# A change to a kernel

A Trainium2 kernel in Tile for eight cores. Each change is traced through the code before it is run; then its result is given, and at the end why.

## The inputs

From the reference program:

~~~python
D_MODEL = 2048
BATCH = 1
SEQ = 256
DEPTH = 2
CHUNK = 64
Q_BLOCK = 128
ROPE_THETA = 10000.0
EPS = 1e-6
NEG = -1e30
D_MIX = D_MODEL
D_FF = 4 * D_MODEL
A_HEADS = 4
A_DQK = D_MIX // 16
A_DV = 2 * A_DQK
A_WIDTH = A_HEADS * A_DV
B_GROUPS = 4
B_CH = D_MIX // 16
B_WIDTH = B_GROUPS * B_CH
B_BLOCK = 128
C_HEADS = 4
C_DH = D_MIX // 16
C_WIDTH = C_HEADS * C_DH
IDX_HEADS = 8
IDX_DH = D_MIX // 32
TOPK_MAX = 256
IN_SIZES = (
    A_HEADS * 2 * A_DQK,
    A_HEADS * 2 * A_DQK,
    A_HEADS * A_DV,
    B_WIDTH,
    B_WIDTH,
    C_WIDTH,
    C_WIDTH,
    C_WIDTH,
    IDX_HEADS * IDX_DH,
    IDX_DH,
    IDX_HEADS,
)
N_IN = sum(IN_SIZES)
kernel_name = "hybrid_diffattn_gmlp_dsa_trunk"
_drawn_inputs = setup_float32
def setup_float32(seed: int = 0) -> dict:
    key = jax.random.key(0)
    ks = jax.random.split(key, 17)
    def nrm(k, shape, s):
        return jax.random.normal(k, shape, jnp.float32) * s
    L = DEPTH
    return {
        "x": nrm(ks[0], (BATCH, SEQ, D_MODEL), 1.0),
        "c": nrm(ks[1], (BATCH, D_MODEL), 1.0),
        "w_mod": nrm(ks[2], (L, D_MODEL, 6 * D_MODEL), 0.5 * D_MODEL ** -0.5),
        "b_mod": nrm(ks[3], (L, 6 * D_MODEL), 0.01),
        "w_in": nrm(ks[4], (L, D_MODEL, N_IN), D_MODEL ** -0.5),
        "w_out": nrm(ks[5], (L, D_MIX, D_MODEL), D_MIX ** -0.5),
        "a_qnorm": 1.0 + nrm(ks[6], (L, A_DQK), 0.05),
        "a_knorm": 1.0 + nrm(ks[7], (L, A_DQK), 0.05),
        "a_lambda": nrm(ks[8], (L, 4, A_DQK), 0.1),
        "a_subln": 1.0 + nrm(ks[9], (L, A_DV), 0.05),
        "b_vnorm": 1.0 + nrm(ks[10], (L, B_WIDTH), 0.05),
        "b_ws": nrm(ks[11], (L, B_GROUPS, B_BLOCK, B_BLOCK), B_BLOCK ** -0.5),
        "b_bias": 1.0 + nrm(ks[12], (L, B_GROUPS, B_BLOCK), 0.1),
        "c_qnorm": 1.0 + nrm(ks[13], (L, C_DH), 0.05),
        "c_knorm": 1.0 + nrm(ks[14], (L, C_DH), 0.05),
        "w_ff1": nrm(ks[15], (L, D_MODEL, D_FF), D_MODEL ** -0.5),
        "w_ff2": nrm(ks[16], (L, D_FF, D_MODEL), D_FF ** -0.5),
    }
def setup_float32(seed=0):
    import zlib
    import numpy as np
    out = dict(_drawn_inputs(seed))
    spreads = {}
    factors = {'a_qnorm': 8.0,
     'a_knorm': 8.0,
     'a_subln': 4.952,
     'b_vnorm': 8.0,
     'b_bias': 3.747,
     'c_qnorm': 8.0,
     'c_knorm': 8.0}
    for name, (base, spread) in spreads.items():
        noise = np.random.default_rng([zlib.crc32(name.encode()), seed]).standard_normal(out[name].shape)
        drawn = base * np.exp(spread * noise) if base else spread * noise
        out[name] = __import__('jax').numpy.asarray(drawn.astype(out[name].dtype))
    for name, factor in factors.items():
        out[name] = (out[name] * factor).astype(out[name].dtype)
    return out
def setup_inputs():
    return {k: jnp.asarray(v).astype(jnp.bfloat16) for k, v in setup_float32(0).items()}
~~~

## The kernel

This version passes the check below. Parts that the changes do not touch are left out, as marked.

~~~python
import math
import numpy as np
import concourse.bass as bass
import concourse.tile as tile
from concourse import mybir
BF = mybir.dt.bfloat16
H = mybir.dt.float16
F = mybir.dt.float32
AF = mybir.ActivationFunctionType
ALU = mybir.AluOpType
AX = mybir.AxisListType
EPS = 1e-6
NEG = -1e30
G = [list(range(8))]
SC = 128 ** -0.5
DEPTH = 3
NOSYNC = mybir.DependencyInfo(mybir.DependencyClass.NoSync, mybir.DependencyReason.DATA)
SYNC = mybir.DependencyInfo(mybir.DependencyClass.Sync, mybir.DependencyReason.DATA)
def input_shard_spec():
    ax = ("core_a", "core_b", "hbm")
    return {
        "x": (None, None, ax),
        "w_out": (None, None, ax),
        "w_ff1": (None, None, ax),
        "w_ff2": (None, ax, None),
    }
def _rope_half(dim):
    inv = (1.0 / (np.float32(10000.0) ** (np.arange(0, dim, 2, dtype=np.float32) / np.float32(dim)))).astype(np.float32)
    ang = (np.arange(256, dtype=np.float32)[:, None] * inv[None, :]).astype(np.float32)
    return np.cos(ang).astype(np.float32), np.sin(ang).astype(np.float32)
def kernel(tc, ins, outs):
    nc = tc.nc
    V, S, P, T = nc.vector, nc.scalar, nc.gpsimd, nc.tensor
# ... lines 34 to 38 left out
    with tc.sbuf_pool(name="const", bufs=1) as cp, tc.sbuf_pool(name="wts", bufs=9) as wp, \
# ... lines 40 to 43 left out
        def mmt(name):
            return pmm.tile([128, 512], F, name=name, tag="mm")
        def smt(name, shape=(128, 512), dt=F):
            return psm.tile(list(shape), dt, name=name, tag="sm")
        c16 = cp.tile([16, 128], BF, name="c16")
        nc.sync.dma_start(out=c16[:], in_=ins["c"][0].rearrange("(k p) -> k p", p=128))
        xs = op.tile([128, 2, 256], BF, name="xs", tag="iT")
# ... lines 51 to 54 left out
        bm = cp.tile([12, 2, 128], BF, name="bm")
        bmv = ins["b_mod"].rearrange("l (i d) -> (l i) d", d=2048)
        chain = []
        fz = cp.tile([1, 2], BF, name="fz")
        def fence(t):
            nc.sync.dma_start(out=fz[:], in_=t[0:1, 0:2])
        def wload(out, in_, depth=DEPTH):
            i = nc.sync.dma_start(out=out, in_=in_)
            chain.append(i)
            if len(chain) > depth:
                tc.add_manual_dep(i.ins, chain[-1 - depth].ins.name, SYNC)
        def by_role(A, I0, I1, D):
            with tc.If(pid < 4) as c:
                A()
            with c.Else():
                with tc.If(pid < 6) as c2:
                    with tc.If(pid < 5) as c3:
                        I0()
                    with c3.Else():
                        I1()
                with c2.Else():
                    D()
        def load_mod(l, ch):
            t = mp.tile([128, 4096], BF, name=f"wm{l}_{ch}", tag="m")
            v = t[:].rearrange("p (k e) -> p k e", k=16)
            src = ins["w_mod"][l].rearrange("(k p) n -> p k n", p=128)
            for q in range(2):
                wload(v[:, q * 8:(q + 1) * 8, :], src[:, q * 8:(q + 1) * 8, bass.ds(psp * 256 + ch * 2048, 256)])
            return v
        def load_win(l):
            ts = [wp.tile([128, 4096], BF, name=f"wi{l}_{q}", tag="w") for q in range(4)]
# ... lines 86 to 88 left out
            for q in range(4):
                rows = src[:, q * 4:(q + 1) * 4, :]
                def ld(a, g, n, c0, stride, off):
                    v = rows[:, :, c0:c0 + g * stride].rearrange("p k (g n) -> p k g n", g=g)
                    nc.sync.dma_start(out=vs[q][:, :, a:a + g * n].rearrange("p k (g n) -> p k g n", g=g), in_=v[:, :, :, bass.ds(off, n)])
                if q >= 2:
                    fence(ts[q - 2])
                with tc.If(psp < 4) as c:
                    for z in range(2):
                        v = rows[:, 2 * z:2 * z + 2, 0:3072].rearrange("p k (g n) -> p k g n", g=3)
                        for kk in range(2):
                            nc.sync.dma_start(out=vs[q][:, 2 * z + kk, 0:768].rearrange("p (g n) -> p g n", g=3), in_=v[:, kk, :, bass.ds(hd * 256, 256)])
                with c.Else():
                    with tc.If(psp < 6) as c2:
                        nc.sync.dma_start(out=vs[q][:, :, 0:584], in_=rows[:, :, 5632:6216])
                        for i in range(2):
# ... lines 105 to 114 left out
        def load_wout(l):
            t = wop.tile([128, 4096], BF, name=f"wo{l}", tag="wo")
            v = t[:].rearrange("p (k e) -> p k e", k=16)
            src = ins["w_out"][l].rearrange("(k p) n -> p k n", p=128)
            for q in range(2):
                wload(v[:, q * 8:(q + 1) * 8, :], src[:, q * 8:(q + 1) * 8, :])
            return v
        def load_ff1(l):
            src = ins["w_ff1"][l].rearrange("(k p) n -> p k n", p=128)
            vs = []
            for q in range(4):
                t = wp.tile([128, 4096], BF, name=f"f1{l}_{q}", tag="w")
                v = t[:].rearrange("p (k e) -> p k e", k=8)
                for z in range(2):
                    k0 = (q % 2) * 8 + z * 4
                    wload(v[:, z * 4:(z + 1) * 4, :], src[:, k0:k0 + 4, (q // 2) * 512:(q // 2 + 1) * 512], 2 - l)
                vs.append(v)
            return vs
        def load_ff2(l):
            src = ins["w_ff2"][l].rearrange("(k p) n -> p k n", p=128)
            vs = []
            for q in range(4):
                t = wp.tile([128, 4096], BF, name=f"f2{l}_{q}", tag="w")
                v = t[:].rearrange("p (k e) -> p k e", k=8)
                for z in range(2):
                    wload(v[:, z * 4:(z + 1) * 4, :], src[:, z * 4:(z + 1) * 4, q * 512:(q + 1) * 512], 2 - l)
                vs.append(v)
            return vs
        def load_small():
            pb = lambda a: a[(slice(None),) * len(a.shape)].partition_broadcast(128)
            def A():
                nc.sync.dma_start(out=gq[:, 0, :, :], in_=pb(ins["a_qnorm"]))
                nc.sync.dma_start(out=gq[:, 1, :, :], in_=pb(ins["a_knorm"]))
                nc.sync.dma_start(out=sub[:], in_=pb(ins["a_subln"]))
                nc.sync.dma_start(out=alam[:], in_=pb(ins["a_lambda"]))
            def B():
                nc.sync.dma_start(out=vg[:], in_=pb(ins["b_vnorm"][:, bass.ds(hd * 128, 128)]))
                nc.sync.dma_start(out=bws[:], in_=ins["b_ws"][:, bass.ds(hd, 1)].rearrange("l o i j -> i (l o) j"))
                nc.sync.dma_start(out=bbi[:], in_=pb(ins["b_bias"][:, bass.ds(hd, 1), :].rearrange("l o i -> l (o i)")))
            def D():
                nc.sync.dma_start(out=gq[:, 0, :, :], in_=pb(ins["c_qnorm"]))
                nc.sync.dma_start(out=gq[:, 1, :, :], in_=pb(ins["c_knorm"]))
            with tc.If(psp < 4) as c:
                A()
            with c.Else():
                B()
                with tc.If(psp >= 6):
                    D()
        wm, win, wo, f1, f2 = {}, {}, {}, {}, {}
        ropef = cp.tile([128, 2, 192], F, name="ropef")
        gq = cp.tile([128, 2, 2, 128], BF, name="gq")
        sub = op.tile([128, 2, 256], BF, name="sub", tag="g2")
        alam = op.tile([128, 2, 4, 128], BF, name="alam", tag="g1")
        vg = cp.tile([128, 2, 128], BF, name="vg")
        bws = cp.tile([128, 2, 128], BF, name="bws")
        bbi = cp.tile([128, 2, 128], BF, name="bbi")
        wm[0, 0], wm[0, 1] = load_mod(0, 0), load_mod(0, 1)
        nc.sync.dma_start(out=bm[:], in_=bmv[:, bass.ds(psp * 256, 256)].rearrange("q (h p) -> q h p", p=128))
        nc.scalar.dma_start(out=ropef[:], in_=tab_d[:].rearrange("(b p) e -> p b e", p=128))
        win[0] = load_win(0)
        for ch in range(2, 4):
            wm[0, ch] = load_mod(0, ch)
        wo[0] = load_wout(0)
        for ch in range(4, 6):
            wm[0, ch] = load_mod(0, ch)
        f1[0] = load_ff1(0)
        f2[0] = load_ff2(0)
        pid = nc.partition_id()
        p4, p5 = (pid + 4) & 7, (pid + 3) & 7
        onesf = cp.tile([128, 128], F, name="onesf")
        V.memset(onesf[:], 1.0)
        idf = cp.tile([128, 128], F, name="idf")
        P.memset(idf[:], 0.0)
        P.affine_select(out=idf[:], in_=idf[:], compare_op=ALU.not_equal, fill=1.0, base=0, pattern=[[-1, 128]], channel_multiplier=1)
        idb = cp.tile([128, 128], BF, name="idb")
        V.tensor_copy(idb[:], idf[:])
        idh = cp.tile([128, 128], H, name="idh")
        V.tensor_copy(idh[:], idf[:])
        sel = cp.tile([128, 128], F, name="sel")
        V.memset(sel[:], 0.0)
        V.memset(sel[:].rearrange("p (a b) -> p a b", b=32)[:, :, 0:1], 1.0)
        mkl = cp.tile([128, 128], BF, name="mkl")
        V.memset(mkl[:], 0.0)
        V.memset(mkl[0:1, 0:64], 1.0)
        mkr = cp.tile([128, 128], BF, name="mkr")
        V.memset(mkr[:], 0.0)
        V.memset(mkr[0:1, 64:128], NEG)
        epsc = cp.tile([128, 2], F, name="epsc")
        V.memset(epsc[:, 0:1], EPS)
        V.memset(epsc[:, 1:2], -2.0 * 0.7978845608028654)
        cz = cp.tile([128, 16, 32], H, name="cz")
        V.memset(cz[:], 0.0)
        shz = cp.tile([128, 16, 32], H, name="shz")
        V.memset(shz[:], 0.0)
        onesh = cp.tile([128, 128], H, name="onesh")
        V.memset(onesh[:], 1.0)
        ikz = cp.tile([128, 4, 64], H, name="ikz")
        P.memset(ikz[:], 0.0)
        mmsg = [cp.tile([128, 386 - 2 * b], H, name=f"mmsg{b}") for b in range(2)]
        msk = [cp.tile([128, 128 * (b + 1)], BF, name=f"msk{b}") for b in range(2)]
        for b in range(2):
            P.memset(mmsg[b][:], 0.0)
            P.memset(msk[b][:], 0.0)
        cf = op.tile([16, 128], F, name="cf", tag="pe")
        V.tensor_copy(cf[:], c16[:])
        ce = op.tile([16, 128], F, name="ce", tag="on")
        V.tensor_scalar(ce[:], cf[:], -1.0, 80.0, op0=ALU.mult, op1=ALU.min)
        S.activation(ce[:], ce[:], AF.Exp)
        V.tensor_scalar_add(ce[:], ce[:], 1.0)
        V.reciprocal(ce[:], ce[:])
        V.tensor_tensor(cf[:], cf[:], ce[:], op=ALU.mult)
        ch2 = op.tile([16, 2, 128], H, name="ch2", tag="scr")
# ... lines 227 to 232 left out
        bmT = cp.tile([128, 12, 2], F, name="bmT")
# ... lines 234 to 237 left out
        xT = cp.tile([128, 2, 256], F, name="xT")
# ... lines 239 to 243 left out
        modc = [cp.tile([128, 6, 2], F, name=f"modc{l}") for l in range(2)]
        osc = [cp.tile([128, 2, 2], F, name=f"osc{l}") for l in range(2)]
        def mod_mm(l, pr, wv, tag="mev"):
            ps = mmt(f"pm{l}{pr}")
            for c in range(2):
                for kt in range(16):
                    j = kt % 4
                    T.matmul(ps[32 * j:32 * j + 32, c * 256:(c + 1) * 256], lhsT=cz[:, kt, :], rhs=wv[c][:, kt, :],
                             start=(kt < 4), stop=(kt >= 12), tile_position=(0, 32 * j))
            ev = op.tile([128, 512], F, name=f"mev{l}{pr}", tag=tag)
            S.copy(ev[:], ps[:])
            return ev
        def mod_fin(l, pr, ev):
            p2 = smt(f"pm2{l}{pr}", (128, 2, 2))
            for c in range(2):
                for h in range(2):
                    T.matmul(p2[:, c, h:h + 1], lhsT=ev[:, c * 256 + h * 128:c * 256 + (h + 1) * 128], rhs=onesf[:, 0:1],
                             start=True, stop=True)
            V.tensor_tensor(modc[l][:, 2 * pr:2 * pr + 2, :], p2[:], bmT[:, l * 6 + 2 * pr:l * 6 + 2 * pr + 2, :], op=ALU.add)
            if pr == 0:
                V.tensor_scalar_add(osc[l][:, 0, :], modc[l][:, 1, :], 1.0)
            if pr == 2:
                V.tensor_scalar_add(osc[l][:, 1, :], modc[l][:, 4, :], 1.0)
        def mod_pair(l, pr, wv):
            mod_fin(l, pr, mod_mm(l, pr, wv))
        sends = []
        def in_order():
            for i in reversed(nc.cur_bb.bb.instructions):
                if "HostgenTrigger" in type(i).__name__ and i.name not in sends:
                    if sends:
                        tc.add_manual_dep(i, sends[-1], NOSYNC)
                    sends.append(i.name)
                    return
            assert False
        def allgather(dst, src, st):
            with tc.collective(replica_groups=G, shared_outs=[dst], sems=1, stream=st) as cc:
                cc.remote_dma_broadcast_einops(dst, src, remote_sem=cc.sems[0], repeat="R p f -> S p R f")
                in_order()
                cc.wait_inc(cc.sems[0], 16, acquire=[dst])
        def alltoall(dst, src, st):
            with tc.collective(replica_groups=G, shared_outs=[dst], sems=1, stream=st) as cc:
                cc.remote_dma_broadcast_einops(dst, src, remote_sem=cc.sems[0], rearrange="R p S f -> S p R f")
                in_order()
                cc.wait_inc(cc.sems[0], 16, acquire=[dst])
        def y_msg(l, b, which, shl=None):
            base = 512 if which == 0 else 256
            W = base + 2 + (4 if shl is not None else 0)
            return ap.tile([128, W // 2], F, name=f"ym{l}{b}{which}", tag=f"ym{which}"), W, base
        def y_pre(l, b, which, shl=None, msg=None):
            mf, W, base = y_msg(l, b, which, shl) if msg is None else msg
            m = mf[:].bitcast(H)
            xb = xT[:, :, b * 128:(b + 1) * 128]
            sq = op.tile([128, 2, 128], F, name=f"sq{l}{b}{which}", tag="sq")
# ... lines 297 to 308 left out
        def y_ssq(l, b, which, pre):
            mf, sq, W, base = pre
            pq = smt(f"pq{l}{b}{which}", (128, 1))
            for j in range(2):
                T.matmul(pq[:], lhsT=sq[:, j, :], rhs=onesf[:, 0:1], start=(j == 0), stop=(j == 1))
            S.copy(mf[:, base // 2:base // 2 + 1], pq[:])
        def y_send(l, b, which, pre):
            mf, W, base = pre[0], pre[-2], pre[-1]
            y = ap.tile([128, 8, W // 2], F, name=f"yr{l}{b}{which}", tag="yr0" if which == 0 else "rcv")
            allgather(y[:], mf[:], b)
            return y, y[:].rearrange("p r w -> p (r w)").bitcast(H).rearrange("p (r w) -> p r w", r=8)
        def y_post(l, b, which, pre):
            y_ssq(l, b, which, pre)
            return y_send(l, b, which, pre)
        def norms(y, l, b, which):
            base = 512 if which == 0 else 256
            f = y[0]
            ss = ap.tile([128, 4], F, name=f"ss{l}{b}{which}", tag="ss")
            V.reduce_sum(ss[:, 0:1], f[:, :, base // 2:base // 2 + 1].rearrange("p r o -> p (r o)"), axis=AX.X)
            S.activation(ss[:, 0:1], ss[:, 0:1], AF.Ln, scale=1.0 / 2048, bias=epsc[:, 0:1])
            S.activation(ss[:, 1:2], ss[:, 0:1], AF.Exp, scale=-0.5)
            return ss
        def put_shift(view, base, n):
            for i in range(2):
                if i < n:
                    V.tensor_copy(shz[:, :, i:i + 1].rearrange("p (r j) o -> p r (j o)", j=2), view[:, :, base + 2 * i:base + 2 * i + 2])
                else:
                    V.memset(shz[:, :, i:i + 1], 0.0)
        def shift_mm(ps, off, n, wv):
            for kt in range(16):
                j = kt % 4
                T.matmul(ps[32 * j:32 * j + 32, off:off + n], lhsT=shz[:, kt, :], rhs=wv(kt),
                         start=(kt < 4), stop=(kt >= 12), tile_position=(0, 32 * j))
        def shift_steps(l, ranges, out):
# ... lines 343 to 350 left out
            for ps, (a, e) in zip(pss, ranges):
                n = e - a
                sv = op.tile([128, 2, 512], H, name=f"sv{l}{a}", tag=f"sev{a > 0}")
# ... lines 354 to 356 left out
        def shift_in_b(l, parts):
            for a, e, sv in parts:
                n = e - a
                pb = mmt(f"pshb{l}{a}")
                for i in range(2):
                    T.matmul(pb[:, 0:n], lhsT=onesh[:], rhs=sv[:, i, 0:n], start=(i == 0), stop=(i == 1))
                S.copy(shb[:, a:e], pb[:, 0:n])
        def touch(pss):
            for ps in pss:
                T.matmul(ps[:, 0:1], lhsT=idh[:], rhs=idh[:, 0:1], start=True, stop=True)
        def adv(g, n):
            for _ in range(n):
                next(g, None)
        def shift_ff(l, bk):
            ev = op.tile([128, 1024], H, name=f"sff{l}", tag="sevFalse")
            for g in range(2):
                ps = bk[1 + g]
                shift_mm(ps, 0, 512, lambda kt: f1[l][2 * g + kt // 8][:, kt % 8, :])
                S.copy(ev[:, g * 512:(g + 1) * 512], ps[:])
            for g in range(2):
                ps = bk[3 - 2 * g]
                T.matmul(ps[:], lhsT=onesh[:], rhs=ev[:, g * 512:(g + 1) * 512], start=True, stop=True)
                S.copy(shb[:, g * 512:(g + 1) * 512], ps[:])
        def proj_steps(l, b, groups, pss):
            for kt in range(16):
                R, j = kt // 2, kt % 2
                w = win[l][kt // 4][:, kt % 4, :]
                hi = y1[b][1][:, R, j * 128:(j + 1) * 128]
                lo = y1[b][1][:, R, 256 + j * 128:256 + (j + 1) * 128]
                for ps, (a, e, k) in zip(pss, groups):
                    if kt == 0:
                        T.matmul(ps[:, 0:e - a], lhsT=hi, rhs=w[:, a:e], start=True, stop=False)
                for ps, (a, e, k) in zip(pss, groups):
                    if k:
                        T.matmul(ps[:, 0:k], lhsT=lo, rhs=w[:, a:a + k], start=False, stop=False)
                for ps, (a, e, k) in zip(pss, groups):
                    if kt > 0:
                        T.matmul(ps[:, 0:e - a], lhsT=hi, rhs=w[:, a:e], start=False, stop=(kt == 15))
                yield
        def banks(l, b):
            return [mmt(f"pp{l}{b}{i}") for i in range(2)]
        def proj(l, b, groups):
            pss = banks(l, b)
            for _ in proj_steps(l, b, groups, pss):
                pass
            return pss
        def evac(l, b, groups, pss):
            for ps, (a, e, k) in zip(pss, groups):
                V.scalar_tensor_tensor(Pt[b][:, a:e], ps[:, 0:e - a], rr[b][:, 1:2], shb[:, a:e], op0=ALU.mult, op1=ALU.add)
        cg = [cp.tile([128, 2, 2, 128], F, name="cg")] * 2
        sg = [cp.tile([128, 2, 2, 128], F, name="sg")] * 2
        c64 = cp.tile([128, 2, 64], F, name="c64")
        s64 = cp.tile([128, 2, 64], F, name="s64")
        nlam = [cp.tile([128, 1], F, name=f"nlam{l}") for l in range(2)]
        subg = [cp.tile([128, 256], F, name=f"subg{l}") for l in range(2)]
        wsT = [cp.tile([128, 128], H, name=f"wsT{l}") for l in range(2)]
        def tables(l):
            for b in range(2):
                cs, sn = ropef[:, b, 0:64], ropef[:, b, 64:128]
                g = gq[:, :, l, :]
                V.tensor_tensor(cg[l][:, b, :, :].rearrange("p q (h d) -> p q h d", h=2), cs.unsqueeze(1).unsqueeze(1).to_broadcast([128, 2, 2, 64]),
                                g.rearrange("p q (h d) -> p q h d", h=2), op=ALU.mult)
                snb = sn.unsqueeze(1).to_broadcast([128, 2, 64])
                V.tensor_tensor(sg[l][:, b, :, 64:128], snb, g[:, :, 0:64], op=ALU.mult)
                V.scalar_tensor_tensor(sg[l][:, b, :, 0:64], snb, -1.0, g[:, :, 64:128], op0=ALU.mult, op1=ALU.mult)
        def idx_tables():
            for b in range(2):
                for h in range(2):
                    V.tensor_copy(c64[:, b, h * 32:(h + 1) * 32], ropef[:, b, 128:160])
                V.tensor_copy(s64[:, b, 32:64], ropef[:, b, 160:192])
                V.tensor_scalar_mul(s64[:, b, 0:32], ropef[:, b, 160:192], -1.0)
        def prep_A(l):
            li = 0.8 - 0.6 * math.exp(-0.3 * l)
            pr = op.tile([128, 2, 128], F, name=f"lp{l}", tag="scr2")
            V.tensor_tensor(pr[:, 0, :], alam[:, l, 0, :], alam[:, l, 1, :], op=ALU.mult)
            V.tensor_tensor(pr[:, 1, :], alam[:, l, 2, :], alam[:, l, 3, :], op=ALU.mult)
            ls = op.tile([128, 2], F, name=f"ls{l}", tag="ls")
            V.reduce_sum(ls[:], pr[:], axis=AX.X)
            S.activation(ls[:], ls[:], AF.Exp)
            V.tensor_tensor(nlam[l][:], ls[:, 1:2], ls[:, 0:1], op=ALU.subtract)
            V.tensor_scalar_add(nlam[l][:], nlam[l][:], -li)
            V.tensor_scalar_mul(subg[l][:], sub[:, l, :], 1.0 - li)
        def prep_B(l):
            V.memset(bws[0:64, l, 64:128], 0.0)
            pw = smt(f"pw{l}", (128, 128), BF)
            T.transpose(pw[:], bws[:, l, :], idb[:])
            V.tensor_copy(wsT[l][:], pw[:])
        KT = [cp.tile([128, 2, 256], H, name="KT")] * 2
        VV = [cp.tile([128, 2, 256], H, name="VV")] * 2
        IKT = [cp.tile([128, 2, 256], H, name="IKT")] * 2
        QTC = [cp.tile([128, 2, 128], H, name=f"QTC{b}") for b in range(2)]
        Pt = [cp.tile([128, 1024], F, name=f"Pt{b}") for b in range(2)]
        shb = cp.tile([128, 1024], F, name="shb")
        acc = [cp.tile([128, 128 * (b + 1)], F, name=f"acc{b}") for b in range(2)]
        def rope_norm(Pt, c0, nq, l, b, nm, ilv=iter(())):
            n = 2 * nq
            src = Pt[:, c0:c0 + n * 128].rearrange("p (q m d) -> p q m d", q=2, m=nq)
            ssq = op.tile([128, n], F, name=f"rs{nm}", tag="rs")
            next(ilv, None)
            scr = op.tile([128, 128], F, name=f"scr{nm}", tag="scr")
            for i in range(n):
                S.activation(scr[:], Pt[:, c0 + i * 128:c0 + (i + 1) * 128], AF.Square, accum_out=ssq[:, i:i + 1])
            S.activation(ssq[:], ssq[:], AF.Ln, scale=1.0 / 128, bias=epsc[:, 0:1])
            S.activation(ssq[:], ssq[:], AF.Exp, scale=-0.5)
            t1 = op.tile([128, 2, nq, 128], F, name=f"t1{nm}", tag="rt1")
            t2 = op.tile([128, 2, nq, 128], F, name=f"t2{nm}", tag="rt2")
            cgb = cg[l][:, b, :, :].unsqueeze(2).to_broadcast([128, 2, nq, 128])
            V.tensor_tensor(t1[:], src, cgb, op=ALU.mult)
            adv(ilv, 2)
            for h in range(2):
# ... lines 467 to 470 left out
            o = op.tile([128, n, 128], H, name=f"qk{nm}", tag="qk")
            V.tensor_tensor(o[:], t1[:].rearrange("p q m d -> p (q m) d"), ssq[:].unsqueeze(2).to_broadcast([128, n, 128]), op=ALU.mult)
            return o
        def heads_A(l, b, fill=lambda n: None):
            qk = rope_norm(Pt[b], 0, 2, l, b, f"A{l}{b}")
            V.tensor_copy(VV[l][:, b, :], Pt[b][:, 512:768])
            fill(6)
            pt = smt(f"ptA{l}{b}", (128, 4, 128), H)
            for i in range(4):
                T.transpose(pt[:, i, :], qk[:, i, :], idh[:])
            S.copy(QTC[b][:], pt[:, 0:2, :])
            V.tensor_copy(KT[l][:, :, b * 128:(b + 1) * 128], pt[:, 2:4, :])
        def mixers_A(l, b, fill=lambda n: None, extra=lambda: None):
            nk = 128 * (b + 1)
            QT = QTC[b]
# ... lines 486 to 489 left out
            mx = op.tile([128, 2], F, name=f"mx{l}{b}", tag="mx")
            V.reduce_max(mx[:], ps[:, :, 0:nk], axis=AX.X)
            V.tensor_scalar_mul(mx[:], mx[:], -SC)
            pe = op.tile([128, 2, 256], H, name=f"pe{l}{b}", tag="pe")
            sm = op.tile([128, 2], F, name=f"sm{l}{b}", tag="smx")
# ... lines 495 to 499 left out
            aw = op.tile([128, 256], H, name=f"aw{l}{b}", tag="aw")
# ... lines 501 to 506 left out
            aT = op.tile([128, 2, 128], H, name=f"aT{l}{b}", tag="aT")
# ... lines 508 to 511 left out
            scr = op.tile([128, 256], F, name=f"scrA{l}{b}", tag="scr2")
            so = op.tile([128, 1], F, name=f"so{l}{b}", tag="so")
# ... lines 514 to 516 left out
            on = op.tile([128, 256], H, name=f"on{l}{b}", tag="on")
# ... lines 518 to 523 left out
        def prep_C(l, b, ilv, fill=lambda n: None):
            qk = rope_norm(Pt[b], 0, 2, l, b, f"C{l}{b}", ilv)
            S.copy(VV[l][:, b, :], Pt[b][:, 512:768])
            fill(3)
            pt = smt(f"ptC{l}{b}", (128, 4, 128), H)
            for i in range(4):
                T.transpose(pt[:, i, :], qk[:, i, :], idh[:])
            adv(ilv, 1)
            S.copy(QTC[b][:], pt[:, 0:2, :])
            V.tensor_copy(KT[l][:, :, b * 128:(b + 1) * 128], pt[:, 2:4, :])
            adv(ilv, 1)
        def attn_C(l, b, bias):
            nk = 128 * (b + 1)
            ps = smt(f"psC{l}{b}", (128, 2, 256))
            for m in range(2):
                T.matmul(ps[:, m, 0:nk], lhsT=QTC[b][:, m, :], rhs=KT[l][:, m, 0:nk], start=True, stop=False)
                T.matmul(ps[:, m, 0:nk], lhsT=idb[:], rhs=bias, start=False, stop=True)
            mx = op.tile([128, 2], F, name=f"mxc{l}{b}", tag="mx")
            V.reduce_max(mx[:], ps[:, :, 0:nk], axis=AX.X)
            V.tensor_scalar_mul(mx[:], mx[:], -SC)
            pe = IKT[l]
            sm = op.tile([128, 2], F, name=f"smc{l}{b}", tag="smx")
            for m in range(2):
                S.activation(pe[:, m, 0:nk], ps[:, m, 0:nk], AF.Exp, scale=SC, bias=mx[:, m:m + 1], accum_out=sm[:, m:m + 1])
            for m in range(2):
                V.reciprocal(sm[:, m:m + 1], sm[:, m:m + 1])
                V.tensor_scalar_mul(pe[:, m, 0:nk], pe[:, m, 0:nk], sm[:, m:m + 1])
        def attn_C2(l, b):
            pe = IKT[l]
            pa = smt(f"paC{l}{b}", (128, 2, 2, 128), H)
            for m in range(2):
                for k in range(b + 1):
                    T.transpose(pa[:, m, k, :], pe[:, m, k * 128:(k + 1) * 128], idh[:])
            aT = op.tile([128, 2, 2, 128], H, name=f"aTc{l}{b}", tag="aT")
            V.tensor_copy(aT[:, 0, 0:b + 1, :], pa[:, 0, 0:b + 1, :])
            S.copy(aT[:, 1, 0:b + 1, :], pa[:, 1, 0:b + 1, :])
            po = smt(f"poC{l}{b}", (128, 2, 128))
            for m in range(2):
                for k in range(b + 1):
                    T.matmul(po[:, m, :], lhsT=VV[l][:, k, m * 128:(m + 1) * 128], rhs=aT[:, m, k, :], start=(k == 0), stop=(k == b))
            V.tensor_copy(mmsg[b][:, 0:256], po[:].rearrange("p m t -> p (m t)"))
        def rope64(l, b, c0, n, nm):
            src = Pt[b][:, c0:c0 + n * 64].rearrange("p (h d) -> p h d", d=64)
            t1 = op.tile([128, 9, 64], F, name=f"it1{nm}", tag="rt1")
            t2 = op.tile([128, 9, 64], F, name=f"it2{nm}", tag="rt2")
            iq = op.tile([128, 9, 2, 64], H, name=f"iq{nm}", tag="iq")
            parts = [(0, n)] if n == 1 else [(4, n), (0, 4)]
            for u, v in parts:
                w = v - u
                V.tensor_tensor(t1[:, u:v, :], src[:, u:v, :], c64[:, b, :].unsqueeze(1).to_broadcast([128, w, 64]), op=ALU.mult)
                for h in range(2):
                    V.tensor_tensor(t2[:, u:v, h * 32:(h + 1) * 32], src[:, u:v, (1 - h) * 32:(2 - h) * 32],
                                    s64[:, b, h * 32:(h + 1) * 32].unsqueeze(1).to_broadcast([128, w, 32]), op=ALU.mult)
                V.tensor_tensor(t1[:, u:v, :], t1[:, u:v, :], t2[:, u:v, :], op=ALU.add)
                S.copy(iq[:, u:v, 0, :], t1[:, u:v, :])
            for u, v in parts:
                V.tensor_tensor(iq[:, u:v, 1, :], t1[:, u:v, :], iq[:, u:v, 0, :], op=ALU.subtract)
            return iq
        def put_ik(l, b, iq, i):
            V.tensor_copy(ikz[:, 0, :], iq[:, i, 0, :])
            V.tensor_copy(ikz[:, 1, :], iq[:, i, 0, :])
            V.tensor_copy(ikz[:, 2, :], iq[:, i, 1, :])
            pk = smt(f"pk{l}{b}", (128, 2, 128), H)
            for h in range(2):
                T.transpose(pk[:, h, :], ikz[:, 2 * h:2 * h + 2, :].rearrange("p a d -> p (a d)"), idh[:])
            S.copy(IKT[l][:, :, b * 128:(b + 1) * 128], pk[:])
        def scores(l, b):
            nk = 128 * (b + 1)
            iq = rope64(l, b, 0, 9, f"{l}{b}")
            put_ik(l, b, iq, 8)
            yield
            iT = op.tile([128, 8, 128], H, name=f"iT{l}{b}", tag="iT")
            for g in (1, 0):
                pi = smt(f"pi{l}{b}{g}", (128, 4, 128), H)
                for h in range(4):
                    T.transpose(pi[:, h, :], iq[:, 4 * g + h, :, :].rearrange("p a d -> p (a d)"), idh[:])
                (S.copy if g else V.tensor_copy)(iT[:, 4 * g:4 * g + 4, :], pi[:])
            ac = acc[b]
            yield
            for g in range(4):
                ps = smt(f"pis{l}{b}{g}", (128, 2, 256))
                for i in range(2):
                    h = 2 * g + i
                    T.matmul(ps[:, i, 0:nk], lhsT=iT[:, h, :], rhs=IKT[l][:, 0, 0:nk], start=True, stop=False)
                    T.matmul(ps[:, i, 0:nk], lhsT=iT[:, h, :], rhs=IKT[l][:, 1, 0:nk], start=False, stop=True)
                R = ap.tile([128, 2, 256], F, name=f"R{l}{b}{g}", tag="R")
                S.activation(R[:, :, 0:nk], ps[:, :, 0:nk], AF.Relu)
                for i in range(2):
                    h = 2 * g + i
                    w = Pt[b][:, 576 + h:577 + h]
                    if h == 0:
                        V.tensor_scalar_mul(ac[:], R[:, 0, 0:nk], w)
                    else:
                        V.scalar_tensor_tensor(ac[:], R[:, i, 0:nk], w, ac[:], op0=ALU.mult, op1=ALU.add)
                yield
            V.memset(ac[0:64, nk - 64:nk], NEG)
        def topk(l, b, lo, hi):
            ac = acc[b]
            for r in range(lo, hi):
                m8 = op.tile([128, 8], F, name=f"m8{l}{b}{r}", tag="m8")
                V.max(m8[:], ac[:])
                V.match_replace(ac[:], m8[:], ac[:], -3.0e38)
            if hi == 8:
                V.tensor_scalar(msk[b][:], ac[:], -2.0e38, NEG, op0=ALU.is_gt, op1=ALU.mult)
        def mix_B_steps(l, b, c0, slot, keep=None):
            U = Pt[b][:, c0:c0 + 256]
            g1 = op.tile([128, 256], F, name=f"g1{l}{b}", tag="gB1")
            g2 = op.tile([128, 256], F, name=f"g2{l}{b}", tag="gB2")
            k0 = 2.0 * 0.7978845608028654
            S.activation(g1[:], U, AF.Square)
            S.activation(g1[:], g1[:], AF.Identity, scale=-k0 * 0.044715, bias=epsc[:, 1:2])
            yield
            V.tensor_tensor(g1[:], g1[:], U, op=ALU.mult)
            V.tensor_scalar_min(g1[:], g1[:], 80.0)
            yield
            S.activation(g1[:], g1[:], AF.Exp)
            S.activation(g1[:], g1[:], AF.Ln, bias=onesf[:, 0:1])
            S.activation(g1[:], g1[:], AF.Exp, scale=-1.0)
            yield
            V.tensor_tensor(g2[:], g1[:], U, op=ALU.mult)
            yield
            sv = op.tile([128, 1], F, name=f"sv{l}{b}", tag="sv")
            scr = op.tile([128, 128], F, name=f"scB{l}{b}", tag="scrB")
            S.activation(scr[:], g2[:, 128:256], AF.Square, accum_out=sv[:])
            S.activation(sv[:], sv[:], AF.Ln, scale=1.0 / 128, bias=epsc[:, 0:1])
            S.activation(sv[:], sv[:], AF.Exp, scale=-0.5)
            vn = op.tile([128, 2, 128], H, name=f"vn{l}{b}", tag="vn") if keep is None else keep
            S.copy(vn[:, 1, :], g2[:, 0:128])
            yield
            V.scalar_tensor_tensor(vn[:, 0, :], g2[:, 128:256], sv[:, 0:1], vg[:, l, :], op0=ALU.mult, op1=ALU.mult)
            if keep is None:
                yield from mix_B_end(l, b, slot, vn)
        def mix_B_end(l, b, slot, vn):
            pz = smt(f"pz{l}{b}", (128, 128))
            pu = smt(f"pu{l}{b}", (128, 128), H)
            T.matmul(pz[:], lhsT=vn[:, 0, :], rhs=wsT[l][:], start=True, stop=True)
            T.transpose(pu[:], vn[:, 1, :], idh[:])
            yield
            zz = op.tile([128, 128], F, name=f"zz{l}{b}", tag="zz")
            V.tensor_tensor(zz[:], pz[:], bbi[:, l, :], op=ALU.add)
            V.tensor_tensor(mmsg[b][:, slot * 128:(slot + 1) * 128], zz[:], pu[:], op=ALU.mult)
        def mix_B(l, b, c0, slot):
            for _ in mix_B_steps(l, b, c0, slot):
                pass
        QA, VA = (0, 512, 512), (512, 768, 0)
        IQ, IKB, BB = (0, 512, 512), (512, 840, 72), (584, 840, 0)
        CQ, CVB = (0, 512, 0), (512, 1024, 0)
        order = [(h, j, 2 * h + j) for h in range(4) for j in range(2)] + \
                [(4 + g, 0 if g < 2 else 2, 8 + g) for g in range(4)] + [(6 + h // 2, h % 2, 12 + h) for h in range(4)]
        def bcast_mask(l, b):
            mk = ap.tile([128, 8, 128 * (b + 1)], BF, name=f"mk{l}{b}", tag="rcv")
            allgather(mk[:], msk[b][:], b)
            return mk[:, 4 + b, :]
        def bcast_mix(l, b):
            W = 386 - 2 * b
            mr = ap.tile([128, 8, W], H, name=f"mr{l}{b}", tag="yr0")
            allgather(mr[:], mmsg[b][:], b)
            return mr
        def out_mm(l, b, mr):
            pw = mmt(f"pwo{l}{b}")
            for j in range(2):
                for i, (R, s, kt) in enumerate(order):
                    T.matmul(pw[:, j * 128:(j + 1) * 128], lhsT=wo[l][:, kt, j * 128:(j + 1) * 128],
                             rhs=mr[:, R, s * 128:(s + 1) * 128], start=(i == 0), stop=(i == 15))
            return pw
        def out_upd(l, b, pw):
            for j in range(2):
                xb = xT[:, j, b * 128:(b + 1) * 128]
                V.scalar_tensor_tensor(xb, pw[:, j * 128:(j + 1) * 128], modc[l][:, 2, j:j + 1], xb, op0=ALU.mult, op1=ALU.add)
            return y_pre(l, b, 1)
        def ff_in_mm(l, b, ps, g, kt):
            R, j = kt // 2, kt % 2
            T.matmul(ps[:], lhsT=y2[b][1][:, R, j * 128:(j + 1) * 128], rhs=f1[l][2 * g + kt // 8][:, kt % 8, :],
                     start=(kt == 0), stop=(kt == 15))
        def ff_in(l, b, early=None):
            nn = norms(y2[b], l, b, 1)
            ff = ap.tile([128, 8, 128], BF, name=f"ff{l}{b}", tag="ff")
            ft = op.tile([128, 1024], BF, name=f"ft{l}{b}", tag="sevFalse")
            def turn(g):
                pt = smt(f"pft{l}{b}{g}", (128, 4, 128), BF)
                for i in range(4):
                    T.transpose(pt[:, i, :], ft[:, g * 512 + i * 128:g * 512 + (i + 1) * 128], idb[:])
                (V.tensor_copy if g else S.copy)(ff[:, 4 * g:4 * g + 4, :], pt[:])
            for g in range(2):
                ps, k0 = early[g] if early else (mmt(f"pf{l}{b}{g}"), 0)
                for kt in range(k0, 16):
                    ff_in_mm(l, b, ps, g, kt)
                    if g == 1 and kt == 11:
                        turn(0)
                        yield ff
                h = op.tile([128, 512], F, name=f"h{l}{b}{g}", tag="mev")
                for z in range(2):
                    c = slice(z * 256, (z + 1) * 256)
                    o = slice(g * 512 + z * 256, g * 512 + (z + 1) * 256)
                    V.scalar_tensor_tensor(h[:, c], ps[:, c], nn[:, 1:2], shb[:, o], op0=ALU.mult, op1=ALU.add)
                    V.scalar_tensor_tensor(ft[:, o], h[:, c], 0.0, h[:, c], op0=ALU.max, op1=ALU.mult)
                yield ff
            turn(1)
            yield ff
        def ff_out_mm(l, ff, ps, g, lo, hi):
            for ft in range(lo, hi):
                T.matmul(ps[:], lhsT=ff[:, ft, :], rhs=f2[l][g][:, ft, :], start=(ft == 0), stop=(ft == 7))
        def ff_out_ev(snd, ps, g):
            (S.copy if g % 2 else V.tensor_copy)(snd[:, 2 * g:2 * g + 2, :], ps[:])
        def ff_out(l, b, ff, snd, g):
            ps = mmt(f"pg{l}{b}{g}")
            ff_out_mm(l, ff, ps, g, 0, 8)
            ff_out_ev(snd, ps, g)
        def ff_out2(l, b, ff, snd, turn):
            pss = [mmt(f"pg{l}{b}{g}") for g in range(2)]
            for g in range(2):
                ff_out_mm(l, ff, pss[g], g, 0, 4)
            next(turn)
            for g in range(2):
                ff_out_mm(l, ff, pss[g], g, 4, 8)
                ff_out_ev(snd, pss[g], g)
        def ff_send(l, b, snd):
            rv = ap.tile([128, 8, 256], BF, name=f"rcv{l}{b}", tag="rcv")
            alltoall(rv[:], snd[:], b)
            return rv
        def new_snd(l, b):
            return op.tile([128, 8, 256], BF, name=f"snd{l}{b}", tag="snd")
        def ff_sum(l, b, rv):
            ps = mmt(f"pr{l}{b}")
            for j in range(2):
                for R in range(8):
                    T.matmul(ps[:, j * 128:(j + 1) * 128], lhsT=rv[:, R, j * 128:(j + 1) * 128], rhs=idb[:], start=(R == 0), stop=(R == 7))
            for j in range(2):
                xb = xT[:, j, b * 128:(b + 1) * 128]
                V.scalar_tensor_tensor(xb, ps[:, j * 128:(j + 1) * 128], modc[l][:, 5, j:j + 1], xb, op0=ALU.mult, op1=ALU.add)
        mod_pair(0, 0, [wm[0, 0], wm[0, 1]])
        pre = [y_pre(0, b, 0, 0) for b in range(2)]
        y1 = [y_post(0, b, 0, pre[b]) for b in range(2)]
        rr = [None, None]
        for l in range(2):
            rr[0] = norms(y1[0], l, 0, 0)
            put_shift(y1[0][1], 514, 2)
            bk = banks(l, 0)
            touch(bk)
            roles = [([QA, VA], bk, [(0, 512), (512, 768)]), ([IQ, IKB], bk, [(0, 512), (512, 840)]),
                     ([IKB], bk[1:], [(0, 512), (512, 840)]), ([CQ, CVB], bk, [(0, 512), (512, 1024)])]
            pg = [proj_steps(l, 0, gr, b_) for gr, b_, sh in roles]
            def part(n):
                by_role(*[(lambda g=g: adv(g, n)) for g in pg])
            def last_part(i):
                gr, b_, sh = roles[i]
                if l == 0:
                    [lambda: (tables(0), prep_A(0), prep_A(1)), idx_tables, idx_tables, lambda: tables(0)][i]()
                parts = []
                if l == 0:
                    ss = shift_steps(l, sh, parts)
                    for q in range(4):
                        adv(pg[i], 3)
                        next(ss)
                    next(ss, None)
                    if i:
                        prep_B(0)
                        prep_B(1)
                    adv(pg[i], 4)
                    shift_in_b(l, parts)
                else:
                    adv(pg[i], 16)
                evac(l, 0, gr, b_)
            def first_part(i):
                parts = []
                for _ in shift_steps(l, roles[i][2], parts):
                    pass
                adv(pg[i], 6)
                shift_in_b(l, parts)
            if l == 1:
                by_role(*[(lambda i=i: first_part(i)) for i in range(4)])
                ff_sum(0, 1, rv1)
                pre = y_pre(1, 1, 0)
                part(3)
                y1[1] = y_post(1, 1, 0, pre)
            by_role(*[(lambda i=i: last_part(i)) for i in range(4)])
            touch(bk)
            def mods():
                mod_fin(l, 1, mev)
                V.tensor_copy(mmsg[0][:, 384:386], modc[l][:, 3, :])
            mev = mod_mm(l, 1, [wm[l, 2], wm[l, 3]])
            with tc.If(p4 < 1):
                sc, ib = scores(l, 0), mix_B_steps(l, 0, 584, 0)
                if l == 1:
                    next(ib)
                    next(sc)
                    next(ib)
                    adv(sc, 2)
                    next(ib)
                    adv(sc, 1)
                    next(ib)
                    adv(sc, 1)
                    next(ib)
                adv(sc, 9)
                topk(l, 0, 0, 1)
                if l == 1:
                    next(ib)
                topk(l, 0, 1, 3)
                if l == 1:
                    next(ib, None)
                topk(l, 0, 3, 5)
                mods()
                topk(l, 0, 5, 8)
            mk0 = bcast_mask(l, 0)
            rr[1] = norms(y1[1], l, 1, 0)
            nxt = banks(l, 1)
            touch(nxt)
            grp = [[QA, VA], [IQ, IKB], [CQ, CVB], [BB]]
            gs = [proj_steps(l, 1, gr, nxt) for gr in grp]
            with tc.If(pid < 4):
                adv(gs[0], 2)
                heads_A(l, 0, lambda n: adv(gs[0], 2))
                mixers_A(l, 0, lambda n: adv(gs[0], n), mods)
                adv(gs[0], 99)
                evac(l, 1, grp[0], nxt)
            with tc.If(p4 < 1):
                if l == 0:
                    mix_B(l, 0, 584, 0)
                adv(gs[3], 16)
            with tc.If(pid >= 6):
                adv(gs[2], 5)
                prep_C(l, 0, mix_B_steps(l, 0, 768, 2), lambda n: adv(gs[2], n))
                mods()
                adv(gs[2], 16)
                evac(l, 1, grp[2], nxt)
                prep_C(l, 1, iter(()))
                attn_C(l, 0, mk0)
                attn_C2(l, 0)
            with tc.If(p5 < 1):
                adv(gs[1], 3)
                put_ik(l, 0, rope64(l, 0, 512, 1, f"k{l}"), 0)
                mods()
                ib = mix_B_steps(l, 0, 584, 0)
                adv(ib, 5)
                adv(gs[1], 16)
                adv(ib, 3)
                evac(l, 1, grp[1], nxt)
            mr0 = bcast_mix(l, 0)
            mev2 = mod_mm(l, 2, [wm[l, 4], wm[l, 5]], "snd")
            with tc.If(p4 < 1):
                evac(l, 1, [BB], nxt)
            with tc.If(pid < 4):
                heads_A(l, 1)
            with tc.If(p5 < 1):
                for _ in scores(l, 1):
                    pass
                topk(l, 1, 0, 3)
            mod_fin(l, 2, mev2)
            with tc.If(pid >= 6):
                for _ in mix_B_steps(l, 1, 768, 2, QTC[0]):
                    pass
            pw = out_mm(l, 0, mr0)
            pre = out_upd(l, 0, pw)
            put_shift(mr0[:], 384, 1)
            y2 = [y_post(l, 0, 1, pre)]
            with tc.If(p5 < 1):
                topk(l, 1, 3, 8)
            mk1 = bcast_mask(l, 1)
            touch(nxt)
            fb = [mmt(f"pf{l}0{i}") for i in range(4)]
            touch(fb)
            def front():
                shift_ff(l, fb)
                for kt in range(16):
                    ff_in_mm(l, 0, fb[0], 0, kt)
            with tc.If(pid < 4) as c:
                mixers_A(l, 1, extra=front)
            with c.Else():
                front()
            with tc.If(p4 < 2):
                for _ in mix_B_steps(l, 1, 584, 0, QTC[1]):
                    pass
            for kt in range(8):
                ff_in_mm(l, 0, fb[2], 1, kt)
            fi = ff_in(l, 0, [(fb[0], 16), (fb[2], 8)])
            next(fi)
            with tc.If(pid >= 6):
                attn_C(l, 1, mk1)
                for _ in mix_B_end(l, 1, 2, QTC[0]):
                    pass
            with tc.If(p4 < 2):
                for _ in mix_B_end(l, 1, 0, QTC[1]):
                    pass
            next(fi)
            with tc.If(pid >= 6):
                attn_C2(l, 1)
            ff0 = next(fi)
            mr1 = bcast_mix(l, 1)
            snd = new_snd(l, 0)
            ff_out2(l, 0, ff0, snd, fi)
            if l == 0:
                for ch in range(4):
                    wm[1, ch] = load_mod(1, ch)
                win[1] = load_win(1)
                wo[1] = load_wout(1)
                f1[1] = load_ff1(1)
                for ch in range(4, 6):
                    wm[1, ch] = load_mod(1, ch)
                f2[1] = load_ff2(1)
            pw = out_mm(l, 1, mr1)
            pre = out_upd(l, 1, pw)
            if l == 0:
                mev = mod_mm(1, 0, [wm[1, 0], wm[1, 1]])
            y2.append(y_post(l, 1, 1, pre))
            ff_out(l, 0, ff0, snd, 2)
            if l == 0:
                mod_fin(1, 0, mev)
            ff_out(l, 0, ff0, snd, 3)
            rv0 = ff_send(l, 0, snd)
            if l == 0:
                with tc.If(pid < 4):
                    tables(1)
                with tc.If(pid >= 6):
                    tables(1)
            fi = ff_in(l, 1)
            adv(fi, 2)
            ff1_ = next(fi)
            ff_sum(l, 0, rv0)
            def finish(b):
                pf = smt(f"pfin{b}", (128, 2, 128))
                for j in range(2):
                    T.transpose(pf[:, j, :], xT[:, j, b * 128:(b + 1) * 128], idf[:])
                fo = ap.tile([128, 256], BF, name=f"fo{b}", tag="fo")
                V.tensor_copy(fo[:], pf[:].rearrange("p j d -> p (j d)"))
                fr = ap.tile([128, 8, 256], BF, name=f"fr{b}", tag="rcv")
                allgather(fr[:], fo[:], b)
                nc.sync.dma_start(out=outs[0][0][b * 128:(b + 1) * 128, :], in_=fr[:].rearrange("p r d -> p (r d)"))
            snd = new_snd(l, 1)
            if l == 0:
                pre = y_pre(1, 0, 0, 1)
            ff_out2(l, 1, ff1_, snd, fi)
            if l == 0:
                y1 = [y_post(1, 0, 0, pre), None]
            if l == 1:
                finish(0)
            ff_out(l, 1, ff1_, snd, 2)
# ... lines 960 to 965 left out
~~~

## The check

Each version is built for the chip and then run in the instruction-level simulator with its race detector on. The run must end, and the outputs must be finite and agree with the reference within bounds. A version can fail by a data race, a semaphore race, a deadlock, NaN or inf, wrong values, a read of memory that it has not written, or a refusal by the build. The simulator fills memory that was never written with NaN and refuses most reads of bytes that still belong to an earlier tile. Tile gives a tile its slot at its first write; tiles of one tag take their slots in the order in which the code first writes them, while other ready work may be reordered; a deadlock over slots is found when the kernel is built.

## Change 1, to the kernel above

~~~diff
--- before.py
+++ after.py
@@ -669,7 +669,7 @@
         IQ, IKB, BB = (0, 512, 512), (512, 840, 72), (584, 840, 0)
         CQ, CVB = (0, 512, 0), (512, 1024, 0)
         order = [(h, j, 2 * h + j) for h in range(4) for j in range(2)] + \
-                [(4 + g, 0 if g < 2 else 2, 8 + g) for g in range(4)] + [(6 + h // 2, h % 2, 12 + h) for h in range(4)]
+                [(4 + g, 2, 8 + g) for g in range(4)] + [(6 + h // 2, h % 2, 12 + h) for h in range(4)]
         def bcast_mask(l, b):
             mk = ap.tile([128, 8, 128 * (b + 1)], BF, name=f"mk{l}{b}", tag="rcv")
             allgather(mk[:], msk[b][:], b)
@@ -803,7 +803,7 @@
                 V.tensor_copy(mmsg[0][:, 384:386], modc[l][:, 3, :])
             mev = mod_mm(l, 1, [wm[l, 2], wm[l, 3]])
             with tc.If(p4 < 1):
-                sc, ib = scores(l, 0), mix_B_steps(l, 0, 584, 0)
+                sc, ib = scores(l, 0), mix_B_steps(l, 0, 584, 2)
                 if l == 1:
                     next(ib)
                     next(sc)
@@ -838,7 +838,7 @@
                 evac(l, 1, grp[0], nxt)
             with tc.If(p4 < 1):
                 if l == 0:
-                    mix_B(l, 0, 584, 0)
+                    mix_B(l, 0, 584, 2)
                 adv(gs[3], 16)
             with tc.If(pid >= 6):
                 adv(gs[2], 5)
@@ -853,7 +853,7 @@
                 adv(gs[1], 3)
                 put_ik(l, 0, rope64(l, 0, 512, 1, f"k{l}"), 0)
                 mods()
-                ib = mix_B_steps(l, 0, 584, 0)
+                ib = mix_B_steps(l, 0, 584, 2)
                 adv(ib, 5)
                 adv(gs[1], 16)
                 adv(ib, 3)
@@ -891,7 +891,7 @@
             with c.Else():
                 front()
             with tc.If(p4 < 2):
-                for _ in mix_B_steps(l, 1, 584, 0, QTC[1]):
+                for _ in mix_B_steps(l, 1, 584, 2, QTC[0]):
                     pass
             for kt in range(8):
                 ff_in_mm(l, 0, fb[2], 1, kt)
@@ -899,11 +899,8 @@
             next(fi)
             with tc.If(pid >= 6):
                 attn_C(l, 1, mk1)
-                for _ in mix_B_end(l, 1, 2, QTC[0]):
-                    pass
-            with tc.If(p4 < 2):
-                for _ in mix_B_end(l, 1, 0, QTC[1]):
-                    pass
+            for _ in mix_B_end(l, 1, 2, QTC[0]):
+                pass
             next(fi)
             with tc.If(pid >= 6):
                 attn_C2(l, 1)
~~~

### Trace

1. The hunks in order.
 - Hunk 1: `order` takes all four B groups from slot 2. Cores 4 and 5 formerly supplied slot 0. It touches the columns read from `mr` in `out_mm`.
 - Hunk 2: `scores(l, 0), mix_B_steps(l, 0, 584, 2)` on core 4; `mmsg[0]` columns 256:384 instead of 0:128.
 - Hunk 3: `mix_B(l, 0, 584, 2)` on core 4 for l = 0; the same columns.
 - Hunk 4: core 5, `mix_B_steps(l, 0, 584, 2)`; the same columns.
 - Hunk 5: cores 4 and 5, block 1, slot 2, with `keep` now `QTC[0]` instead of `QTC[1]`.
 - Hunk 6: two guarded `mix_B_end` calls become one unguarded `mix_B_end(l, 1, 2, QTC[0])`. It touches `wsT[l]`, `bbi`, `QTC[0]`, `idh`, PSUM tag "sm", op tag "zz" and `mmsg[1]`.

2. Column bounds. `mmsg[b]` has width `386 - 2 * b`, so 386 and 384. Slot 2 is 256:384, which fits both. For b = 0, columns 384:386 hold `modc` from `mods()`, and slot 2 ends exactly before them. No overlap and no out-of-bounds access.

3. The readers against the writers. `order` has 16 entries:
 - (0..3, 0..1) from the A heads;
 - (4,2,8), (5,2,9), (6,2,10), (7,2,11) for B;
 - (6,0,12), (6,1,13), (7,0,14), (7,1,15) for C.

 Block 0 writers of slot 2: core 4 through hunk 2 when l = 1 and hunk 3 when l = 0; core 5 through hunk 4; cores 6 and 7 through `mix_B_steps(l, 0, 768, 2)`. All four happen before `bcast_mix(l, 0)`. In block 1 the shared call writes slot 2 before `bcast_mix(l, 1)`. The kt indices are unchanged, so the w_out pairing holds. Slot 0 of cores 4 and 5 keeps the zeros of `P.memset(mmsg[b][:], 0.0)` and `out_mm` takes nothing from it.

4. For l = 0, core 4 creates `ib` in hunk 2 and never steps it, because all of its `next(ib)` calls are under `if l == 1`. Hunk 3 runs a fresh generator there. No double write arises.

5. Does `QTC[0]` collide on cores 4 and 5? Its writers are `heads_A` (pid < 4), `prep_C` (pid >= 6) and `mix_B_steps` with `keep`. Cores 4 and 5 run neither of the first two, so `QTC[0]` is free there. With keep, `S.copy(vn[:, 1, :], g2[:, 0:128])` and the `scalar_tensor_tensor` into `vn[:, 0, :]` fill all [128, 2, 128] before `mix_B_end`. Closed.

6. On cores 6 and 7, `mix_B_steps(l, 1, 768, 2, QTC[0])` runs after `attn_C(l, 0, mk0)`, the last reader of the block 0 query. `attn_C(l, 1, mk1)` reads `QTC[1]`, filled by `prep_C(l, 1, iter(()))`. `QTC[0]` therefore still holds vn at the shared call. Closed.

7. The shared call now also runs on cores 0 to 3. What does each operand hold there? `QTC[0]`: `heads_A(l, 0)` executes `S.copy(QTC[b][:], pt[:, 0:2, :])` with b = 0, so it holds finite Q values. `idh` is set on every core. The transpose into `pu` has fp16 in and out, and both operands of the matmul are fp16, so form and dtype are legal.

8. Who writes `wsT[l]` on cores 0 to 3? The only printed writer is `V.tensor_copy(wsT[l][:], pw[:])` in `prep_B`. Its only calls are `prep_B(0)` and `prep_B(1)` under `if i:` in `last_part`. `by_role` runs i = 0 for `pid < 4`, i = 1 for core 4, i = 2 for core 5, i = 3 for cores 6 and 7. For i = 0 the Python condition is false, so the branch that cores 0 to 3 take contains no `prep_B`. `wsT[0]` and `wsT[1]` are const tiles with names and tags of their own, and no other printed line writes them.

9. Could `bws` or `bbi` offer cover? In `load_small`, `B()` issues the DMAs into `bws` and `bbi` under the Else of `psp < 4`; the first branch runs `A()`, which loads `gq`, `sub` and `alam` only. The definition of `psp` is in left-out lines; the role loads and the role code agree only when it selects the same cores as `pid`. Thus `bbi[:, l, :]` has no printed write on cores 0 to 3 either. The left-out lines of `mixers_A`, `rope_norm` and the others are not used here; the verdict rests on the printed writers.

10. The run on core 0, l = 0. After `front()` and the first `next(fi)`, the `pid >= 6` block is skipped and the unguarded loop begins. `T.matmul(pz[:], lhsT=vn[:, 0, :], rhs=wsT[l][:], start=True, stop=True)` streams 128 columns of `wsT[0]` whose bytes were never written. The simulator fills such memory with NaN; if nothing refused the reads, all 128 × 128 sums in `pz` would be NaN. `V.tensor_tensor(zz[:], pz[:], bbi[:, l, :], op=ALU.add)` would then read the second unwritten tile. The product with `pu` would put NaN in `mmsg[1][:, 256:384]`.

11. Would the NaN reach an output? `bcast_mix(l, 1)` sends all 384 columns, so every core's `mr1` would carry NaN at R = 0..3, slot 2. `out_mm` takes only slots 0 and 1 from R = 0..3. `put_shift(mr0[:], 384, 1)` reads the block 0 message only. The final values would stay right. Damage to the result is therefore excluded, but the read itself is not: the check also fails a read of memory that the version has not written.

12. VectorE operands in the shared call: `zz` takes one PSUM input (`pz`) and one SBUF input; the last op takes SBUF `zz` and PSUM `pu`. The Trainium skill's PSUM page allows at most one PSUM tensor input for a VectorE instruction, and both keep to it. The output is fp16 in SBUF, so the PSUM write-dtype rule does not apply.

13. Slots and order. One `mix_B_end` replaces two, so tags "sm" and "zz" see fewer first writes. Both `pz` and `pu` are consumed within the call. Nothing is held over `next(fi)`, so no circular wait appears. Collectives and their semaphores are unaltered. Tile orders the `mmsg[1]` writes before the broadcast by tracked access.

14. Weighing. Slots, `order`, `QTC[0]` and bounds hold on cores 4 to 7. On cores 0 to 3 the removed guard exposes a read of `wsT[0]`, and then of `bbi`, that no printed line writes there; this happens on every schedule in the first layer. NaN would follow only if that were let through; the first event is the unwritten read. The forecast is a failure by that read, with a NaN report as the near alternative. A pass would need the simulator to tolerate values that no consumer uses.

Verdict before the run: it reads memory that it has not written, or goes out of bounds (chance of passing: 10 in 100).

### Result

The version read memory that it had not written, or went out of bounds.

~~~text
concourse.bass_interp.WorkerFailure: Worker process crashed during simulation: 1 (exit code 1), 2 (exit code 1), 3 (exit code 1), 4 (exit code 1)
Worker 1 raised RuntimeError: Attempt to read data for sbuf tensor wsT0_342 (id: 69) accessed memory that's uninitialized
(The other workers' errors are in this exception's `raised`, and on stderr.)
~~~

## Trying a fix

Steps 8 and 10 found it: the message's `wsT0` is `wsT[0]`, read by the unguarded `mix_B_end(l, 1, 2, QTC[0])`. Counted from one, its workers 1 to 4 are likely cores 0 to 3. Guarding the shared call with `pid >= 4` also spares them `bbi`.

~~~diff
--- before.py
+++ after.py
@@ -900,6 +900,7 @@
             with tc.If(pid >= 6):
                 attn_C(l, 1, mk1)
-            for _ in mix_B_end(l, 1, 2, QTC[0]):
-                pass
+            with tc.If(pid >= 4):
+                for _ in mix_B_end(l, 1, 2, QTC[0]):
+                    pass
             next(fi)
             with tc.If(pid >= 6):
~~~

Cores 4 to 7 all run `prep_B` and fill `QTC[0]` through `keep` before the call, so every operand is written; cores 0 to 3 skip it and keep the zeros in slot 2, which `order` never takes from them. The merged branch opens fewer "sm" and "zz" tiles than the passing kernel. The remaining risk is a fault on cores 4 and 5 from the slot move that the first error hid, which looks small. Chance of passing: 93 in 100.

The patched version passed the check.

The pass confirms that `pid >= 4` around the shared call removes the unwritten read in the simulator; the patched version was not run on a chip. It cures the fault, keeps slot 2, `QTC[0]` and the single call, and gives up only the call on cores 0 to 3. Their slot 2 keeping its zeros rests on left-out lines of `mixers_A`, and the numbering of the workers stays unproven.

## Why change 1 failed

The deciding rule, that a matmul's read of unwritten bytes fails even where nobody uses the result, comes from the check and the message. In the passing kernel the guards `pid >= 6` and `p4 < 2` kept the call on cores that had run `prep_B`.

On a chip the stale bytes would end in slot 2 of `mmsg[1]` on those cores, which `out_mm` never reads, so by the code only the checker objects (not run on a chip).

The trace in hindsight. The forecast was right, and by the true cause. Steps 8 and 10 decided it, and their finding of the unwritten `wsT[0]` read holds.

Step 9 leaned on left-out lines for `psp`, and said so. The result settles the `wsT` read alone. The second read, of the unwritten `bbi`, was never reported; the patched version makes neither read on cores 0 to 3. Its pass also bears out steps 2 to 6 on slots and `QTC[0]`, in the simulator.

To carry over. When a role guard around a call is removed so that all cores run it, list each operand the call reads and find its writer on every newly included core, even where the result is never used there.
